# A change to a kernel

A Trainium2 kernel in Tile. Each change is traced through the code before it is run; then its result is given, and at the end why.

## The inputs

From the reference program:

~~~python
D_MODEL = 1024
BATCH = 1
SEQ = 512
DEPTH = 2
GRID_W = 64
HEAD_DIM = 64
N_HEADS_TOTAL = D_MODEL // HEAD_DIM
A_HEADS = N_HEADS_TOTAL // 4
B_Q_HEADS = N_HEADS_TOTAL // 2
B_KV_HEADS = B_Q_HEADS // 4
C_HEADS = N_HEADS_TOTAL // 4
A_WIDTH = A_HEADS * HEAD_DIM
B_Q_WIDTH = B_Q_HEADS * HEAD_DIM
B_KV_WIDTH = B_KV_HEADS * HEAD_DIM
C_WIDTH = C_HEADS * HEAD_DIM
N_BRANCH = 3
IN_SPLIT_SIZES = (A_WIDTH, A_WIDTH, A_WIDTH, B_Q_WIDTH, B_KV_WIDTH, B_KV_WIDTH,
                  C_WIDTH, C_WIDTH, C_WIDTH, N_BRANCH * D_MODEL)
IN_WIDTH = 3 * A_WIDTH + B_Q_WIDTH + 2 * B_KV_WIDTH + 3 * C_WIDTH + N_BRANCH * D_MODEL
A_PATTERNS = ((128, 1), (512, 4), (2048, 16))
C_WIN_ROWS = 8
C_WIN_COLS = 16
Q_BLOCK = 128
ROPE_THETA = 10000.0
D_FF = 3 * D_MODEL
CONV_WIDTH = 3
EPS = 1e-6
NEG_INF = -1e30
kernel_name = 'hybrid_gated_dilated_axial_neighborhood_encoder'
_drawn_inputs = setup_inputs
def setup_inputs(seed: int = 0) -> dict:
    key = jax.random.key(seed)
    ks = jax.random.split(key, 16)
    f32 = jnp.float32
    def nrm(k, shape, scale):
        return jax.random.normal(k, shape, f32) * scale
    kb = jax.random.split(ks[5], 3)
    w_branch = jnp.concatenate([
        nrm(kb[0], (DEPTH, A_WIDTH, D_MODEL), A_WIDTH ** -0.5),
        nrm(kb[1], (DEPTH, B_Q_WIDTH, D_MODEL), B_Q_WIDTH ** -0.5),
        nrm(kb[2], (DEPTH, C_WIDTH, D_MODEL), C_WIDTH ** -0.5)], axis=1)
    return {
        'x': nrm(ks[0], (BATCH, SEQ, D_MODEL), 1.0),
        'w_in': nrm(ks[1], (DEPTH, D_MODEL, IN_WIDTH), D_MODEL ** -0.5),
        'b_gate': nrm(ks[2], (DEPTH, N_BRANCH * D_MODEL), 0.1),
        'qk_gain': 1.0 + nrm(ks[3], (DEPTH, N_BRANCH, 2, HEAD_DIM), 0.05),
        'rel_pos_bias': nrm(ks[4], (DEPTH, C_HEADS, 2 * C_WIN_ROWS - 1, 2 * C_WIN_COLS - 1), 0.5),
        'w_branch': w_branch,
        'w_out': nrm(ks[6], (DEPTH, D_MODEL, D_MODEL), D_MODEL ** -0.5),
        'norm_mix': 1.0 + nrm(ks[7], (DEPTH, D_MODEL), 0.05),
        'norm_ffn': 1.0 + nrm(ks[8], (DEPTH, D_MODEL), 0.05),
        'w_up': nrm(ks[9], (DEPTH, D_MODEL, 2 * D_FF), D_MODEL ** -0.5),
        'conv_w': nrm(ks[10], (DEPTH, CONV_WIDTH, 2 * D_FF), CONV_WIDTH ** -0.5),
        'conv_b': nrm(ks[11], (DEPTH, 2 * D_FF), 0.02),
        'w_down': nrm(ks[12], (DEPTH, D_FF, D_MODEL), D_FF ** -0.5),
    }
def setup_inputs(seed=0):
    import zlib
    import numpy as np
    out = dict(_drawn_inputs(seed))
    spreads = {}
    factors = {'b_gate': 7.395, 'qk_gain': 4.835, 'norm_mix': 3.452}
    for name, (base, spread) in spreads.items():
        noise = np.random.default_rng([zlib.crc32(name.encode()), seed]).standard_normal(out[name].shape)
        drawn = base * np.exp(spread * noise) if base else spread * noise
        out[name] = __import__('jax').numpy.asarray(drawn.astype(out[name].dtype))
    for name, factor in factors.items():
        out[name] = (out[name] * factor).astype(out[name].dtype)
    return out
~~~

## The kernel

This version passes the check below.

~~~python
from contextlib import ExitStack
import numpy as np
import concourse.bacc as bacc
import concourse.bass as bass
import concourse.tile as tile
from concourse import mybir
from concourse.bass_utils import run_bass_kernel_spmd
from concourse._compat import with_exitstack
F32 = mybir.dt.float32
F32R = mybir.dt.float32r
I32 = mybir.dt.int32
AF = mybir.ActivationFunctionType
ALU = mybir.AluOpType
AX = mybir.AxisListType
PSUM = bass.MemoryType.PSUM
SEQ, D, DFF, DEPTH = 512, 1024, 3072, 2
KD = D // 128
KF = DFF // 128
EPS = 1e-6
BIG = 1e30
NSMALL = 3 * 48 + 48 + 24 + 8 + 8
GRID = np.arange(SEQ).reshape(8, 4, 16).transpose(1, 0, 2).reshape(SEQ)
QA, KA, VA = 0, 256, 512
QB, KB, VB = 768, 1280, 1408
QC, KC, VC = 1536, 1792, 2048
GATE = 2304
@with_exitstack
def encoder(
    ctx: ExitStack,
    tc: tile.TileContext,
    xT: bass.AP,
    w: bass.AP,
    small: bass.AP,
    gains: bass.AP,
    rpb: bass.AP,
    bias_a: bass.AP,
    mask_c: bass.AP,
    rope: bass.AP,
    ident_d: bass.AP,
    out: bass.AP,
):
    nc = tc.nc
    pool = lambda name, **kw: ctx.enter_context(tc.tile_pool(name=name, bufs=1, **kw))
    const = pool("const")
    wpool = pool("wpool")
    res = pool("res")
    ps_acc = pool("ps_acc", space=PSUM)
    ps_s = pool("ps_s", space=PSUM)
    uid = [0]
    def nm(s):
        uid[0] += 1
        return f"{s}_{uid[0]}"
    params = const.tile([128, DEPTH, NSMALL], F32, name="params")
    nc.gpsimd.dma_start(out=params, in_=small)
    ident = const.tile([128, 128], F32, name="ident")
    x_all = res.tile([128, KD, SEQ], F32, name="x_all")
    x = [x_all[:, j] for j in range(KD)]
    for a, b in ((0, 1), (1, 2), (2, 4), (4, 8)):
        nc.scalar.dma_start(out=x_all[:, a:b], in_=xT[:, a:b, :])
    nc.gpsimd.dma_start(out=ident, in_=ident_d)
    ones = const.tile([128, 1], F32, name="ones")
    nc.vector.memset(ones, 1.0)
    maskc = const.tile([128, 112], F32, name="maskc")
    nc.gpsimd.dma_start(out=maskc, in_=mask_c)
    granule = [0]
    def next_w():
        i = granule[0]
        granule[0] += 1
        with tc.high_priority(offset=4000):
            src = wpool.tile([128, 512], F32, tag="raw", bufs=4, name=nm("raw"))
            nc.sync.dma_start(out=src, in_=w[i // 2][:, i % 2, :])
            hi = wpool.tile([128, 512], F32R, tag="whi", bufs=3, name=nm("whi"))
            nc.scalar.copy(hi, src)
            lo = wpool.tile([128, 512], F32R, tag="wlo", bufs=3, name=nm("wlo"))
            nc.vector.tensor_tensor(out=lo, in0=src, in1=hi.bitcast(F32), op=ALU.subtract)
        return hi, lo
    def urgent():
        return tc.high_priority(offset=1000)
    def soon():
        return tc.high_priority(offset=1200)
    def mm3(ps, lh, ll, rh, rl, first, last):
        nc.tensor.matmul(ps, lhsT=lh, rhs=rh, start=first, stop=False)
        nc.tensor.matmul(ps, lhsT=lh, rhs=rl, start=False, stop=False)
        nc.tensor.matmul(ps, lhsT=ll, rhs=rh, start=False, stop=last)
    def feature_group(nk, rhs, evac):
        ps = []
        def step(k):
            if k == 0:
                ps.extend(ps_acc.tile([128, 512], F32, tag="acc", bufs=5, name=nm("acc")) for _ in range(4))
            wh, wl = next_w()
            rh, rl = rhs(k)
            for m in range(4):
                s = slice(m * 128, (m + 1) * 128)
                mm3(ps[m], wh[:, s], wl[:, s], rh, rl, k == 0, k == nk - 1)
                if k == nk - 1:
                    with urgent():
                        evac(m, ps[m])
        return [lambda k=k: step(k) for k in range(nk)]
    def token_group(lhs, width, evac):
        ps = []
        per = 512 // width
        def step(g):
            if g == 0:
                ps.extend(ps_acc.tile([128, 512], F32, tag="acc", bufs=5, name=nm("acc")) for _ in range(4))
            wh, wl = next_w()
            for b in range(4):
                t = slice(b * 128, (b + 1) * 128)
                o = ps[b][:, :width]
                for j in range(per):
                    k = g * per + j
                    c = slice(j * width, (j + 1) * width)
                    xh, xl = lhs(k)
                    nc.tensor.matmul(o, lhsT=xh[:, t], rhs=wh[:, c], start=k == 0, stop=False)
                    nc.tensor.matmul(o, lhsT=xh[:, t], rhs=wl[:, c], start=False, stop=False)
                    nc.tensor.matmul(o, lhsT=xl[:, t], rhs=wh[:, c], start=False, stop=k == KD - 1)
                if g == KD // per - 1:
                    with urgent():
                        evac(b, o)
        return [lambda g=g: step(g) for g in range(KD // per)]
    def run(steps):
        for f in steps:
            f()
    def weave(steps, fill, lead=0):
        run(fill[:lead])
        rest, done, n = fill[lead:], 0, len(steps)
        for i, f in enumerate(steps):
            f()
            upto = (i + 1) * len(rest) // n
            run(rest[done:upto])
            done = upto
    def normed(xs, g, tag, p):
        hs, ls = [], []
        for j in range(KD):
            h = p.tile([128, SEQ], F32R, tag=tag, bufs=2 * KD, name=nm("xh"))
            nc.scalar.activation(out=h, in_=xs[j], func=AF.Copy, scale=g[:, j : j + 1])
            l = p.tile([128, SEQ], F32R, tag=tag, bufs=2 * KD, name=nm("xl"))
            nc.vector.scalar_tensor_tensor(
                out=l, in0=xs[j], scalar=g[:, j : j + 1], in1=h.bitcast(F32), op0=ALU.mult, op1=ALU.subtract
            )
            hs.append(h)
            ls.append(l)
        return hs, ls
    def rsqrt_mean(out, ss, n, width, p):
        x = p.tile([128, 32], F32, tag="nx", bufs=2, name=nm("nx"))[:, :width]
        t = p.tile([128, 32], F32, tag="nt", bufs=2, name=nm("nt"))[:, :width]
        guess = out.bitcast(I32)
        nc.vector.tensor_scalar(out=x, in0=ss, scalar1=1.0 / n, scalar2=EPS, op0=ALU.mult, op1=ALU.add)
        nc.vector.tensor_scalar(
            out=guess, in0=x.bitcast(I32), scalar1=1, scalar2=None, op0=ALU.logical_shift_right
        )
        nc.vector.tensor_scalar(out=guess, in0=guess, scalar1=-1, scalar2=0x5F3759DF, op0=ALU.mult, op1=ALU.add)
        for _ in range(3):
            nc.vector.tensor_tensor(out=t, in0=out, in1=out, op=ALU.mult)
            nc.vector.scalar_tensor_tensor(out=t, in0=t, scalar=-0.5, in1=x, op0=ALU.mult, op1=ALU.mult)
            nc.vector.scalar_tensor_tensor(out=out, in0=t, scalar=1.5, in1=out, op0=ALU.add, op1=ALU.mult)
    def rms(xs, p, acc_tag, sq_tag):
        acc = p.tile([128, SEQ], F32, tag=acc_tag, bufs=1, name=nm("ssacc"))
        for j in range(KD):
            if j == 0:
                nc.scalar.activation(out=acc, in_=xs[0], func=AF.Square)
                continue
            sq = p.tile([128, SEQ], F32, tag=sq_tag, bufs=3, name=nm("sq"))
            nc.scalar.activation(out=sq, in_=xs[j], func=AF.Square)
            nc.vector.tensor_tensor(out=acc, in0=acc, in1=sq, op=ALU.add)
        col = const.tile([128, 8], F32, tag="rcol", bufs=2, name=nm("rcol"))
        rb = const.tile([128, SEQ], F32, tag="rb", bufs=1, name=nm("rb"))
        def columns():
            ps = ps_s.tile([128, 512], F32, tag="b", bufs=3, name=nm("ss"))
            for b in range(4):
                nc.tensor.matmul(
                    ps[:, b : b + 1], lhsT=acc[:, b * 128 : (b + 1) * 128], rhs=ones, start=True, stop=True
                )
            rsqrt_mean(col[:, 0:4], ps[:, 0:4], D, 4, const)
        def rows():
            pb = ps_s.tile([128, 512], F32, tag="b", bufs=3, name=nm("rbp"))
            for b in range(4):
                nc.tensor.transpose(pb[:, b * 128 : (b + 1) * 128], col[:, b : b + 1].to_broadcast([128, 128]), ident)
            nc.scalar.copy(rb, pb)
        return columns, rows, col, rb
    for l in range(DEPTH):
        sm = params[:, l]
        cw = sm[:, 0:144].rearrange("p (c t) -> p c t", c=3)
        cb = sm[:, 144:192]
        bg = sm[:, 192:216]
        g_mix = sm[:, 216:224]
        g_ffn = sm[:, 224:232]
        nc.vector.tensor_scalar(out=bg, in0=bg, scalar1=0.5, scalar2=None, op0=ALU.mult)
        with ExitStack() as actx:
            at = actx.enter_context(tc.tile_pool(name=f"att{l}", bufs=1, reuse_waits="tile"))
            xh, xl = normed(x, g_mix, "A", res)
            columns, rows, rcol, rb = rms(x, at, "o", "qT")
            gn = at.tile([128, 3, 2, 2, 64], F32, tag="gn", name=nm("gn"))
            nc.scalar.dma_start(
                out=gn.rearrange("p a b c d -> p (a b c d)"), in_=gains[l : l + 1, :].to_broadcast([128, 768])
            )
            for br, s in ((0, -0.125), (1, 0.125), (2, -0.125)):
                nc.vector.tensor_scalar(
                    out=gn[:, br, 0], in0=gn[:, br, 0], scalar1=s, scalar2=None, op0=ALU.mult
                )
            def rope_table(br):
                raw_t = at.tile([128, 2, 4, 64], F32, tag="tmp", bufs=2, name=nm("rope_raw"))
                nc.scalar.dma_start(out=raw_t, in_=rope[:, br])
                t = at.tile([128, 2, 2, 4, 64], F32, tag="rope", name=nm("rope"))
                for qk in range(2):
                    for cs in range(2):
                        nc.gpsimd.tensor_tensor(
                            out=t[:, qk, cs],
                            in0=raw_t[:, cs],
                            in1=gn[:, br, qk, cs][:, None, :].to_broadcast([128, 4, 64]),
                            op=ALU.mult,
                        )
                return t
            rt_b = rope_table(1)
            merged = [at.tile([128, SEQ], F32, tag="merged", bufs=8, name=nm("mg")) for _ in range(8)]
            lhs = lambda k: (xh[k], xl[k])
            def headnorm(Q, nh, finish):
                ss = at.tile([128, 4, nh], F32, tag="hss", bufs=2, name=nm("hss"))
                r = at.tile([128, 4, nh], F32, tag="rq", bufs=2, name=nm("rq"))
                def step(b):
                    sq = at.tile([128, nh * 64], F32, tag="tmp", bufs=2, name=nm("hsq"))
                    nc.scalar.activation(out=sq, in_=Q[:, b], func=AF.Square)
                    nc.vector.tensor_reduce(
                        out=ss[:, b], in_=sq.rearrange("p (h d) -> p h d", d=64), axis=AX.X, op=ALU.add
                    )
                    if b < 3:
                        return
                    rsqrt_mean(
                        r.rearrange("p b h -> p (b h)"), ss.rearrange("p b h -> p (b h)"), 64, 4 * nh, at
                    )
                    for c in range(4):
                        Qv = Q[:, c].rearrange("p (h d) -> p h d", d=64)
                        nc.vector.tensor_tensor(
                            out=Qv, in0=Qv, in1=r[:, c, :, None].to_broadcast([128, nh, 64]), op=ALU.mult
                        )
                        finish(c)
                return step
            def rotate(Q, table, ns, nh):
                w_ = ns * nh * 64
                m = at.tile([128, 512], F32, tag="tmp", bufs=2, name=nm("m"))
                mv = m[:, :w_].rearrange("p (s h d) -> p s h d", s=ns, d=64)
                Qv = Q.rearrange("p (s h d) -> p s h d", s=ns, d=64)
                for a, b in ((0, 32), (32, 0)):
                    nc.gpsimd.tensor_tensor(
                        out=mv[:, :, :, a : a + 32],
                        in0=Qv[:, :, :, b : b + 32],
                        in1=table(1)[:, :, None, a : a + 32].to_broadcast([128, ns, nh, 32]),
                        op=ALU.mult,
                    )
                nc.vector.tensor_tensor(
                    out=Qv, in0=Qv, in1=table(0)[:, :, None, :].to_broadcast([128, ns, nh, 64]), op=ALU.mult
                )
                nc.vector.tensor_tensor(out=Q, in0=Q, in1=m[:, :w_], op=ALU.add)
            def put_v(v, b, src):
                s = src.rearrange("p (h d) -> p h d", d=64)
                hi = v[:, b, :, 0:64]
                nc.scalar.activation(out=hi, in_=s, func=AF.Copy, scale=rcol[:, b : b + 1])
                nc.vector.scalar_tensor_tensor(
                    out=v[:, b, :, 64:128],
                    in0=s,
                    scalar=rcol[:, b : b + 1],
                    in1=hi.bitcast(F32),
                    op0=ALU.mult,
                    op1=ALU.subtract,
                )
            def turned(Q, c):
                tp = ps_s.tile([128, 512], F32, tag="b", bufs=3, name=nm("tpq"))
                for b in range(4):
                    nc.tensor.transpose(tp[:, b * 128 : (b + 1) * 128], Q[:, b, c : c + 128], ident)
                return tp
            def q_stack(tp, odd):
                qT = at.tile([128, 512], F32R, tag="qT", bufs=3, name=nm("qT"))
                src = tp[64 * odd : 64 * odd + 64, :]
                nc.scalar.copy(qT[0:64], src)
                nc.vector.tensor_tensor(out=qT[64:128], in0=src, in1=qT[0:64].bitcast(F32), op=ALU.subtract)
                return qT
            def k_stack(tp, odd):
                kh = at.tile([128, 512], F32R, tag="kT", bufs=6, name=nm("kh"))
                kl = at.tile([128, 512], F32R, tag="kT", bufs=6, name=nm("kl"))
                src = tp[64 * odd : 64 * odd + 64, :]
                for i in range(2):
                    nc.scalar.copy(kh[64 * i : 64 * i + 64], src)
                for i in range(2):
                    nc.vector.tensor_tensor(
                        out=kl[64 * i : 64 * i + 64], in0=src, in1=kh[0:64].bitcast(F32), op=ALU.subtract
                    )
                return kh, kl
            def scores(hd, b):
                kb = hd["blocks"](b)
                n = 128 * len(kb)
                win = slice(kb[0] * 128, kb[0] * 128 + n)
                qs = slice(b * 128, (b + 1) * 128)
                ps = ps_s.tile([128, 512], F32, tag="b", bufs=3, name=nm("s"))
                s = ps[:, :n]
                kT = hd["kT"]
                nc.tensor.matmul(s, lhsT=hd["qT"][:, qs], rhs=kT[0][:, win], start=True, stop=False)
                nc.tensor.matmul(s, lhsT=hd["qT"][:, qs], rhs=kT[1][:, win], start=False, stop=True)
                m = at.tile([128, 1], F32, tag="m", bufs=4, name=nm("m"))
                den = at.tile([128, 1], F32, tag="den", bufs=4, name=nm("den"))
                rden = at.tile([128, 1], F32, tag="rden", bufs=4, name=nm("rden"))
                p_ = at.tile([128, 512], F32, tag="p", bufs=3, name=nm("p"))
                p = p_[:, :n]
                with soon():
                    if hd["bias"] is None:
                        nc.vector.tensor_reduce(out=m, in_=s, axis=AX.X, op=ALU.max, negate=True)
                        nc.scalar.activation(out=p, in_=s, func=AF.Exp, bias=m, scale=1.0, accum_out=den)
                    else:
                        nc.vector.tensor_tensor_reduce(
                            out=p, in0=s, in1=hd["bias"](b), op0=ALU.add, op1=ALU.min,
                            scale=1.0, scalar=3e38, accum_out=m,
                        )
                        nc.scalar.activation(out=p, in_=p, func=AF.Exp, bias=m, scale=-1.0, accum_out=den)
                with soon():
                    nc.vector.reciprocal(out=rden, in_=den)
                    nc.vector.tensor_scalar(out=p, in0=p, scalar1=rden, scalar2=None, op0=ALU.mult)
                hd["p", b] = p
            def turn(hd, b):
                kb = hd["blocks"](b)
                if b % 2 == 0:
                    for t in ("th", "tl"):
                        hd[t] = at.tile([128, 4, 256], F32R, tag=t, bufs=1, name=nm(t))
                p = hd.pop(("p", b))
                tp = ps_s.tile([128, 512], F32, tag="b", bufs=3, name=nm("tpp"))
                for i in range(len(kb)):
                    nc.tensor.transpose(tp[:, i * 128 : (i + 1) * 128], p[:, i * 128 : (i + 1) * 128], ident)
                v_ = tp[:, : 128 * len(kb)].rearrange("p (k q) -> p k q", q=128)
                sl = (slice(None), slice(kb[0], kb[-1] + 1), slice(b % 2 * 128, b % 2 * 128 + 128))
                with soon():
                    nc.scalar.copy(hd["th"][sl], v_)
                    nc.vector.tensor_tensor(out=hd["tl"][sl], in0=v_, in1=hd["th"][sl].bitcast(F32), op=ALU.subtract)
            def values(hd, b0):
                if b0 == 0:
                    hd["po"] = ps_s.tile([128, 512], F32, tag="b", bufs=3, name=nm("po"))
                both = [set(hd["blocks"](b)) for b in (b0, b0 + 1)]
                keys = sorted(both[0] | both[1], key=lambda k: (not (k in both[0] and k in both[1]), k))
                for i, kk in enumerate(keys):
                    q = slice(0 if kk in both[0] else 128, 256 if kk in both[1] else 128)
                    o = hd["po"][:, b0 * 128 + q.start : b0 * 128 + q.stop]
                    vk = hd["v"][:, kk, hd["vh"], :]
                    nc.tensor.matmul(o, lhsT=vk, rhs=hd["th"][:, kk, q], start=i == 0, stop=False)
                    nc.tensor.matmul(o, lhsT=vk, rhs=hd["tl"][:, kk, q], start=False, stop=i == len(keys) - 1)
                if b0 == 2:
                    po, odd = hd["po"], hd["h"] % 2
                    if odd == 0:
                        hd["o"] = at.tile([128, 512], F32, tag="o", bufs=1, name=nm("o"))
                    o = hd["o"] if odd == 0 else hd["prev"]["o"]
                    t = at.tile([64, 512], F32, tag="tmp", bufs=2, name=nm("osh"))
                    nc.scalar.copy(t, po[64:128, :])
                    nc.vector.tensor_tensor(out=o[64 * odd : 64 * odd + 64, :], in0=po[0:64, :], in1=t, op=ALU.add)
                    if odd:
                        hd["outs"].append(split_o(o))
            def attention(heads, group=1):
                n = 4 * len(heads)
                def prepare(h, what):
                    pair = heads[h : h + 2]
                    if what == "bias":
                        if pair[0]["bias_prep"] is not None:
                            pair[0]["bias"] = pair[0]["bias_prep"]()
                    elif what == "k":
                        if pair[0]["kc"] is None:
                            return
                        tp = turned(pair[0]["K"], pair[0]["kc"])
                        for i in range(2):
                            kT = k_stack(tp, i)
                            for hd in heads[h + i * group : h + i * group + group]:
                                hd["kT"] = kT
                    else:
                        tp = turned(pair[0]["Q"], pair[0]["qc"])
                        for i, hd in enumerate(pair):
                            hd["qT"] = q_stack(tp, i)
                def slot(s):
                    nxt = s // 8 * 8 + 8
                    def first():
                        if s < n:
                            scores(heads[s // 4], s % 4)
                    def second():
                        t = s - 1
                        if t >= 2 and t % 2 == 0:
                            values(heads[(t - 2) // 4], (t - 2) % 4)
                        if 0 <= t < n:
                            turn(heads[t // 4], t % 4)
                        if nxt < n and s % 8 in (4, 6):
                            prepare(nxt // 4, {4: "k", 6: "q"}[s % 8])
                        if s % 4 == 1 and s // 4 + 1 < len(heads):
                            prepare(s // 4 + 1, "bias")
                    return [first, second]
                for a, b in zip(heads, heads[1:]):
                    b["prev"] = a
                steps = [lambda w=w: prepare(0, w) for w in ("bias", "k", "q")]
                for s in range(n + 2):
                    steps += slot(s)
                return steps
            def split_o(o):
                h = at.tile([128, 512], F32R, tag="oT", bufs=8, name=nm("oh"))
                l_ = at.tile([128, 512], F32R, tag="oT", bufs=8, name=nm("ol"))
                nc.scalar.copy(h, o)
                nc.gpsimd.tensor_tensor(out=l_, in0=o, in1=h.bitcast(F32), op=ALU.subtract)
                return h, l_
            def gates(br):
                gs = []
                def evac(g, m, ps):
                    t = at.tile([128, 512], F32, tag="gate", bufs=8, name=nm("gate"))
                    nc.vector.tensor_tensor(out=t, in0=ps, in1=rb, op=ALU.mult)
                    j = br * 8 + g * 4 + m
                    nc.scalar.activation(out=t, in_=t, func=AF.Tanh, bias=bg[:, j : j + 1], scale=0.5)
                    gs.append(t)
                return gs, [feature_group(KD, lhs, lambda m, ps, g=g: evac(g, m, ps)) for g in range(2)]
            def branch_out(os_, n, gs, first):
                def evac(g, m, ps):
                    j = g * 4 + m
                    if first:
                        nc.vector.scalar_tensor_tensor(
                            out=merged[j], in0=gs[j], scalar=1.0, in1=ps, op0=ALU.add, op1=ALU.mult
                        )
                    else:
                        nc.vector.scalar_tensor_tensor(
                            out=gs[j], in0=gs[j], scalar=1.0, in1=ps, op0=ALU.add, op1=ALU.mult
                        )
                        nc.gpsimd.tensor_tensor(out=merged[j], in0=merged[j], in1=gs[j], op=ALU.add)
                r = []
                for g in range(2):
                    r += feature_group(n, lambda k: os_[k], lambda m, ps, g=g: evac(g, m, ps))
                return r
            def copy_q(Q, b, ps):
                if b % 2:
                    nc.vector.tensor_scalar(out=Q, in0=ps, scalar1=rcol[:, b : b + 1], scalar2=None, op0=ALU.mult)
                else:
                    nc.scalar.activation(out=Q, in_=ps, func=AF.Copy, scale=rcol[:, b : b + 1])
            Qc = at.tile([128, 4, 512], F32, tag="Q", bufs=2, name=nm("Qc"))
            def gain_c(b):
                v_ = Qc[:, b].rearrange("p (s h d) -> p s h d", s=2, d=64)
                nc.gpsimd.tensor_tensor(
                    out=v_, in0=v_, in1=gn[:, 2, :, 0][:, :, None, :].to_broadcast([128, 2, 4, 64]), op=ALU.mult
                )
            norm_c = headnorm(Qc, 8, gain_c)
            def ev_c(b, ps):
                copy_q(Qc[:, b], b, ps)
                norm_c(b)
            proj_c = token_group(lhs, 512, ev_c)
            vC = at.tile([128, 4, 4, 128], F32R, tag="vac", bufs=1, name=nm("vC"))
            vB = at.tile([128, 4, 2, 128], F32R, tag="vb", bufs=1, name=nm("vB"))
            Qk = at.tile([128, 4, 128], F32, tag="Qk", bufs=1, name=nm("Qk"))
            norm_k = headnorm(Qk, 2, lambda b: rotate(Qk[:, b], lambda cs: rt_b[:, 1, cs, b][:, None, :], 1, 2))
            def ev_v(b, ps):
                put_v(vC, b, ps[:, 0:256])
                put_v(vB, b, ps[:, 384:512])
                copy_q(Qk[:, b], b, ps[:, 256:384])
                norm_k(b)
            proj_v = token_group(lhs, 512, ev_v)
            def bias_c(h):
                T = at.tile([128, 8, 48], F32, tag="T", bufs=1, name=nm("T"))
                nc.scalar.dma_start(out=T.rearrange("p a u -> p (a u)"), in_=rpb[l, h])
                bc = at.tile([128, 7, 128], F32, tag="bias", bufs=2, name=nm("bc"))
                off = 0
                for u0, nk in ((16, 2), (0, 3), (0, 2)):
                    nc.gpsimd.tensor_tensor(
                        out=bc[:, off : off + nk, :].rearrange("p k (r c) -> p k r c", c=16),
                        in0=maskc[:, off * 16 : (off + nk) * 16]
                        .rearrange("p (k c) -> p k c", c=16)[:, :, None, :]
                        .to_broadcast([128, nk, 8, 16]),
                        in1=T[:, :, u0 : u0 + nk * 16].rearrange("p r (k c) -> p k r c", c=16),
                        op=ALU.subtract,
                    )
                    off += nk
                f = bc.rearrange("p k c -> p (k c)")
                return lambda b: (f[:, 0:256], f[:, 256:640], f[:, 256:640], f[:, 640:896])[b]
            def head(h, Q, qc, K, kc, v, vh, outs, blocks=lambda b: range(4), bias=None, prep=None):
                return dict(
                    h=h, Q=Q, qc=qc, K=K, kc=kc, v=v, vh=vh, outs=outs, blocks=blocks,
                    bias=bias, bias_prep=prep,
                )
            Qb = at.tile([128, 4, 512], F32, tag="Q", bufs=2, name=nm("Qb"))
            norm_b = headnorm(Qb, 8, lambda b: rotate(Qb[:, b], lambda cs: rt_b[:, 0, cs, b][:, None, :], 1, 8))
            def ev_b(b, ps):
                copy_q(Qb[:, b], b, ps)
                norm_b(b)
            proj_b = token_group(lhs, 512, ev_b)
            oC = []
            near = lambda b: range(max(0, b - 1), min(4, b + 2))
            heads_c = [
                head(h, Qc, h * 64, Qc, 256 + h * 64, vC, h, oC, blocks=near, prep=lambda h=h: bias_c(h))
                for h in range(4)
            ]
            gC, gate_c = gates(2)
            run(proj_c[:5] + [columns] + proj_c[5:7] + [rows] + proj_c[7:])
            weave(attention(heads_c), proj_v + proj_b + gate_c[0], lead=7)
            rt_a = {}
            bias_a_ = []
            def prep_a():
                rt_a[0] = rope_table(0)
                for i in range(2):
                    t = at.tile([128, 2, 512], F32, tag="bias", bufs=2, name=nm("bias_a"))
                    nc.scalar.dma_start(out=t, in_=bias_a[:, 2 * i : 2 * i + 2, :])
                    bias_a_.extend((t[:, 0], t[:, 1]))
            Qa = at.tile([128, 4, 512], F32, tag="Q", bufs=2, name=nm("Qa"))
            norm_a = headnorm(Qa, 8, lambda b: rotate(Qa[:, b], lambda cs: rt_a[0][:, :, cs, b], 2, 4))
            def ev_a(b, ps):
                if b == 0:
                    prep_a()
                copy_q(Qa[:, b], b, ps)
                norm_a(b)
            proj_a = token_group(lhs, 512, ev_a)
            oB = []
            heads_b = [head(h, Qb, h * 64, Qk, None if h else 0, vB, h // 4, oB) for h in range(8)]
            gB, gate_b = gates(1)
            weave(
                attention(heads_b, group=4),
                gate_c[1] + branch_out(oC, 2, gC, True) + gate_b[0] + proj_a + gate_b[1],
            )
            vA = at.tile([128, 4, 4, 128], F32R, tag="vac", bufs=1, name=nm("vA"))
            proj_va = token_group(lhs, 256, lambda b, ps: put_v(vA, b, ps))
            oA = []
            heads_a = [
                head(h, Qa, h * 64, Qa, 256 + h * 64, vA, h, oA, bias=lambda b: bias_a_[b]) for h in range(4)
            ]
            gA, gate_a = gates(0)
            fill = proj_va + branch_out(oB, 4, gB, False) + gate_a[0] + gate_a[1]
            weave(attention(heads_a), fill[:-2], lead=2)
            run(fill[-2:])
            run(branch_out(oA, 2, gA, False))
            mh, ml = [], []
            for j in range(8):
                h_ = res.tile([128, 512], F32R, tag="A", bufs=16, name=nm("mh"))
                nc.scalar.activation(out=h_, in_=merged[j], func=AF.Copy, scale=0.5)
                l_ = res.tile([128, 512], F32R, tag="A", bufs=16, name=nm("ml"))
                nc.vector.scalar_tensor_tensor(
                    out=l_, in0=merged[j], scalar=0.5, in1=h_.bitcast(F32), op0=ALU.mult, op1=ALU.subtract
                )
                mh.append(h_)
                ml.append(l_)
        with ExitStack() as fctx:
            ff = fctx.enter_context(tc.tile_pool(name=f"ffn{l}", bufs=1, reuse_waits="tile"))
            xm = [ff.tile([128, SEQ], F32, tag="xm", bufs=8, name=nm("xm")) for _ in range(8)]
            nat = lambda a: a.rearrange("p (b r c) -> p r b c", b=4, r=8)
            strip = lambda a: a.rearrange("p (r b c) -> p b r c", b=4, r=8)
            def ev_out(g, m, ps):
                j = g * 4 + m
                nc.vector.tensor_tensor(
                    out=xm[j].rearrange("p (r b c) -> p r b c", b=4, r=8),
                    in0=ps.rearrange("p (r b c) -> p r b c", b=4, r=8),
                    in1=nat(x[j]),
                    op=ALU.add,
                )
            for g in range(2):
                run(feature_group(KD, lambda k: (nat(mh[k]), nat(ml[k])), lambda m, ps, g=g: ev_out(g, m, ps)))
            yh, yl = normed(xm, g_ffn, "xg2", ff)
            columns, rows, _, rb2 = rms(xm, ff, "ssacc", "us")
            for half in range(2):
                gh, gl = [], []
                for grp in range(6):
                    cur = {}
                    def ev_up(m, ps, grp=grp):
                        j = half * 12 + grp * 2 + m % 2 + (24 if m >= 2 else 0)
                        us = ff.tile([128, SEQ], F32, tag="us", bufs=3, name=nm("us"))
                        nc.vector.tensor_tensor(out=us, in0=ps, in1=rb2, op=ALU.mult)
                        t = ff.tile([128, SEQ], F32, tag="cv", bufs=5, name=nm("cv"))
                        nc.scalar.activation(
                            out=t, in_=us, func=AF.Identity, scale=cw[:, 1, j : j + 1], bias=cb[:, j : j + 1]
                        )
                        nc.vector.scalar_tensor_tensor(
                            out=t[:, 1:], in0=us[:, : SEQ - 1], scalar=cw[:, 0, j : j + 1], in1=t[:, 1:],
                            op0=ALU.mult, op1=ALU.add,
                        )
                        nc.vector.scalar_tensor_tensor(
                            out=t[:, : SEQ - 1], in0=us[:, 1:], scalar=cw[:, 2, j : j + 1], in1=t[:, : SEQ - 1],
                            op0=ALU.mult, op1=ALU.add,
                        )
                        if m < 2:
                            nc.scalar.activation(out=t, in_=t, func=AF.Gelu_apprx_tanh)
                            cur[m] = t
                        else:
                            u = cur[m - 2]
                            nc.vector.tensor_tensor(out=u, in0=u, in1=t, op=ALU.mult)
                            h_ = ff.tile([128, SEQ], F32R, tag="g", bufs=24, name=nm("gh"))
                            nc.scalar.copy(h_, u)
                            l_ = ff.tile([128, SEQ], F32R, tag="g", bufs=24, name=nm("gl"))
                            nc.vector.tensor_tensor(out=l_, in0=u, in1=h_.bitcast(F32), op=ALU.subtract)
                            gh.append(h_)
                            gl.append(l_)
                    steps = feature_group(KD, lambda k: (yh[k], yl[k]), ev_up)
                    if half == 0 and grp == 0:
                        steps = steps[:5] + [columns] + steps[5:7] + [rows] + steps[7:]
                    run(steps)
                def ev_down(g, m, ps):
                    j = g * 4 + m
                    if half == 0:
                        nc.vector.tensor_tensor(out=xm[j], in0=ps, in1=xm[j], op=ALU.add)
                    else:
                        nc.vector.tensor_tensor(
                            out=x[j].rearrange("p (b r c) -> p b r c", b=4, r=8),
                            in0=ps.rearrange("p (b r c) -> p b r c", b=4, r=8),
                            in1=strip(xm[j]),
                            op=ALU.add,
                        )
                        if l == DEPTH - 1:
                            nc.sync.dma_start(out=out[:, j, :], in_=x[j])
                view = (lambda a: a) if half == 0 else strip
                for g in range(2):
                    run(
                        feature_group(
                            12, lambda k: (view(gh[k]), view(gl[k])), lambda m, ps, g=g: ev_down(g, m, ps)
                        )
                    )
def feature_granules(wm, cols, rows):
    return [wm[r * 128 : (r + 1) * 128][:, cols] for r in rows]
def lay_weights(w_in, w_branch, w_out, w_up, w_down):
    gs = []
    c = lambda a, n: np.arange(a, a + n)
    for l in range(DEPTH):
        wi, wb, wo, wu, wd = w_in[l], w_branch[l], w_out[l], w_up[l], w_down[l]
        k8 = range(8)
        def gate(br, g):
            gs.extend(feature_granules(wi, c(GATE + br * D + g * 512, 512), k8))
        def branch(r0, n):
            for g in range(2):
                gs.extend(feature_granules(wb, c(g * 512, 512), range(r0, r0 + n)))
        gs += feature_granules(wi, np.concatenate([c(QC, 256), c(KC, 256)]), k8)
        gs += feature_granules(wi, np.concatenate([c(VC, 256), c(KB, 128), c(VB, 128)]), k8)
        gs += feature_granules(wi, c(QB, 512), k8)
        gate(2, 0)
        gate(2, 1)
        branch(6, 2)
        gate(1, 0)
        gs += feature_granules(wi, np.concatenate([c(QA, 256), c(KA, 256)]), k8)
        gate(1, 1)
        va = feature_granules(wi, c(VA, 256), k8)
        gs += [np.concatenate([va[2 * i], va[2 * i + 1]], axis=1) for i in range(4)]
        branch(2, 4)
        gate(0, 0)
        gate(0, 1)
        branch(0, 2)
        for g in range(2):
            gs.extend(feature_granules(wo, c(g * 512, 512), k8))
        for half in range(2):
            for grp in range(6):
                j = (half * 12 + grp * 2) * 128
                gs += feature_granules(wu, np.concatenate([c(j, 256), c(DFF + j, 256)]), k8)
            for g in range(2):
                gs += feature_granules(wd, c(g * 512, 512), range(half * 12, half * 12 + 12))
    n = len(gs)
    o = np.empty((n // 2, 128, 2, 512), gs[0].dtype)
    for i, a in enumerate(gs):
        o[i // 2, :, i % 2] = a
    return o
def tables():
    t = GRID
    d = np.abs(t[:, None] - t[None, :])
    n = (d <= 64).astype(np.int64) + ((d <= 256) & (d % 4 == 0)) + (d % 16 == 0)
    b = np.where(n > 0, -np.log(np.maximum(n, 1)), BIG).astype(np.float32)
    bias_a = np.ascontiguousarray(b.reshape(4, 128, SEQ).transpose(1, 0, 2))
    i = np.arange(128) % 16
    parts = []
    for blk, lo, n_ in ((0, 0, 2), (1, 0, 3), (3, 2, 2)):
        q = blk * 16 + i
        start = np.clip(q - 8, 0, 48)[:, None]
        kc = (lo * 16 + np.arange(n_ * 16))[None, :]
        parts.append(np.where((kc >= start) & (kc < start + 16), 0.0, BIG))
    mask_c = np.concatenate(parts, axis=1).astype(np.float32)
    def angles(pos, dim):
        inv = np.float32(10000.0) ** (-np.arange(0, dim, 2, dtype=np.float32) / np.float32(dim))
        return pos.astype(np.float32)[:, None] * inv.astype(np.float32)[None, :]
    a1 = angles(t, 64)
    a2 = np.concatenate([angles(t // 64, 32), angles(t % 64, 32)], axis=1)
    rope = np.empty((2, 2, SEQ, 64), np.float32)
    for j, a in enumerate((a1, a2)):
        cs, sn = np.cos(a.astype(np.float64)), np.sin(a.astype(np.float64))
        rope[j, 0] = np.concatenate([cs, cs], axis=1)
        rope[j, 1] = np.concatenate([-sn, sn], axis=1)
    rope = np.ascontiguousarray(rope.reshape(2, 2, 4, 128, 64).transpose(3, 0, 1, 2, 4))
    return bias_a, mask_c, rope, np.eye(128, dtype=np.float32)
def kernel(x, w_in, b_gate, qk_gain, rel_pos_bias, w_branch, w_out, norm_mix, norm_ffn, w_up, conv_w, conv_b, w_down):
    x, w_in, b_gate, qk_gain, rel_pos_bias, w_branch, w_out, norm_mix, norm_ffn, w_up, conv_w, conv_b, w_down = (
        np.asarray(a)
        for a in (
            x, w_in, b_gate, qk_gain, rel_pos_bias, w_branch, w_out, norm_mix, norm_ffn, w_up, conv_w, conv_b, w_down,
        )
    )
    bias_a, mask_c, rope, ident = tables()
    xT = np.ascontiguousarray(x[0].T[:, GRID].reshape(KD, 128, SEQ).transpose(1, 0, 2))
    per = lambda a: a.reshape(a.shape[0], -1, 128).transpose(2, 0, 1)
    small = np.ascontiguousarray(
        np.concatenate(
            [
                per(conv_w.reshape(DEPTH, -1)),
                per(conv_b),
                per(b_gate),
                per(norm_mix),
                per(norm_ffn),
            ],
            axis=2,
        )
    )
    swapped = np.concatenate([qk_gain[..., 32:], qk_gain[..., :32]], axis=-1)
    gains = np.ascontiguousarray(np.stack([qk_gain, swapped], axis=3).reshape(DEPTH, 768))
    r, i = np.arange(128)[:, None] // 16, np.arange(128)[:, None] % 16
    kr, u = np.arange(384)[None, :] // 48, np.arange(384)[None, :] % 48
    rpb = rel_pos_bias[:, :, kr - r + 7, np.clip(u - i - 1, 0, 30)]
    ins = {
        "xT": xT,
        "w": lay_weights(w_in, w_branch, w_out, w_up, w_down),
        "small": small,
        "gains": gains,
        "rpb": np.ascontiguousarray(rpb),
        "bias_a": bias_a,
        "mask_c": mask_c,
        "rope": rope,
        "ident_d": ident,
    }
    nc = bacc.Bacc("TRN2", target_bir_lowering=False, num_devices=1)
    args = {
        k: nc.dram_tensor(k, a.shape, mybir.dt.from_np(a.dtype), kind="ExternalInput").ap() for k, a in ins.items()
    }
    args["out"] = nc.dram_tensor("out", (128, KD, SEQ), F32, kind="ExternalOutput").ap()
    with tile.TileContext(nc) as tc:
        encoder(tc, **args)
    r = run_bass_kernel_spmd(nc, [ins], core_ids=[0])
    y = r.results[0]["out"].transpose(1, 0, 2).reshape(D, SEQ)
    res = np.empty((1, SEQ, D), y.dtype)
    res[0, GRID, :] = y.T
    return res
~~~

## The check

Each version is built for the chip and then run in the instruction-level simulator with its race detector on. The run must end, and the outputs must be finite and agree with the reference within bounds. A version can fail by a data race, a semaphore race, a deadlock, NaN or inf, wrong values, a read of memory that it has not written, or a refusal by the build. The simulator fills memory that was never written with NaN and refuses most reads of bytes that still belong to an earlier tile. Tile gives a tile its slot at its first write; tiles of one tag take their slots in the order in which the code first writes them, while other ready work may be reordered; a deadlock over slots is found when the kernel is built.

## Change 1, to the kernel above

~~~diff
--- before.py
+++ after.py
@@ -51,24 +51,35 @@
         uid[0] += 1
         return f"{s}_{uid[0]}"
     params = const.tile([128, DEPTH, NSMALL], F32, name="params")
-    nc.gpsimd.dma_start(out=params, in_=small)
+    nc.scalar.dma_start(out=params, in_=small)
     ident = const.tile([128, 128], F32, name="ident")
     x_all = res.tile([128, KD, SEQ], F32, name="x_all")
     x = [x_all[:, j] for j in range(KD)]
-    for a, b in ((0, 1), (1, 2), (2, 4), (4, 8)):
-        nc.scalar.dma_start(out=x_all[:, a:b], in_=xT[:, a:b, :])
     nc.gpsimd.dma_start(out=ident, in_=ident_d)
     ones = const.tile([128, 1], F32, name="ones")
     nc.vector.memset(ones, 1.0)
+    zeros = const.tile([128, SEQ], F32R, name="zeros", tag="rb", bufs=1)
+    nc.vector.memset(zeros.bitcast(F32), 0.0)
+    idle = ps_s.tile([128, 512], F32, tag="b", bufs=3, name="idle")
+    for _ in range(9):
+        nc.tensor.matmul(idle, lhsT=zeros[:, 0:128], rhs=zeros, start=True, stop=True)
     maskc = const.tile([128, 112], F32, name="maskc")
     nc.gpsimd.dma_start(out=maskc, in_=mask_c)
     granule = [0]
+    def load_w(i):
+        src = wpool.tile([128, 512], F32, tag="raw", bufs=4, name=nm("raw"))
+        nc.sync.dma_start(out=src, in_=w[i // 2][:, i % 2, :])
+        return src
+    early = []
+    for i in range(KD):
+        nc.sync.dma_start(out=x[i], in_=xT[:, i, :])
+        if i < 4:
+            early.append(load_w(i))
     def next_w():
         i = granule[0]
         granule[0] += 1
         with tc.high_priority(offset=4000):
-            src = wpool.tile([128, 512], F32, tag="raw", bufs=4, name=nm("raw"))
-            nc.sync.dma_start(out=src, in_=w[i // 2][:, i % 2, :])
+            src = early[i] if i < len(early) else load_w(i)
             hi = wpool.tile([128, 512], F32R, tag="whi", bufs=3, name=nm("whi"))
             nc.scalar.copy(hi, src)
             lo = wpool.tile([128, 512], F32R, tag="wlo", bufs=3, name=nm("wlo"))
@@ -535,13 +546,10 @@
             def ev_out(g, m, ps):
                 j = g * 4 + m
                 nc.vector.tensor_tensor(
-                    out=xm[j].rearrange("p (r b c) -> p r b c", b=4, r=8),
-                    in0=ps.rearrange("p (r b c) -> p r b c", b=4, r=8),
-                    in1=nat(x[j]),
-                    op=ALU.add,
+                    out=xm[j].rearrange("p (r b c) -> p r b c", b=4, r=8), in0=nat(ps), in1=nat(x[j]), op=ALU.add
                 )
             for g in range(2):
-                run(feature_group(KD, lambda k: (nat(mh[k]), nat(ml[k])), lambda m, ps, g=g: ev_out(g, m, ps)))
+                run(feature_group(KD, lambda k: (mh[k], ml[k]), lambda m, ps, g=g: ev_out(g, m, ps)))
             yh, yl = normed(xm, g_ffn, "xg2", ff)
             columns, rows, _, rb2 = rms(xm, ff, "ssacc", "us")
             for half in range(2):
@@ -587,17 +595,16 @@
                     else:
                         nc.vector.tensor_tensor(
                             out=x[j].rearrange("p (b r c) -> p b r c", b=4, r=8),
-                            in0=ps.rearrange("p (b r c) -> p b r c", b=4, r=8),
+                            in0=strip(ps),
                             in1=strip(xm[j]),
                             op=ALU.add,
                         )
                         if l == DEPTH - 1:
                             nc.sync.dma_start(out=out[:, j, :], in_=x[j])
-                view = (lambda a: a) if half == 0 else strip
                 for g in range(2):
                     run(
                         feature_group(
-                            12, lambda k: (view(gh[k]), view(gl[k])), lambda m, ps, g=g: ev_down(g, m, ps)
+                            12, lambda k: (gh[k], gl[k]), lambda m, ps, g=g: ev_down(g, m, ps)
                         )
                     )
 def feature_granules(wm, cols, rows):
~~~

### Trace

1. The hunks in order.
- Hunk 1a: the `params` DMA moves from the gpsimd queue to the scalar queue.
- Hunk 1b: the four scalar-queue loads of `x_all` go; eight sync-queue loads `x[i]` from `xT[:, i, :]` replace them.
- Hunk 1c: new `zeros` [128, 512] F32R in `const`, tag "rb", bufs=1, memset through an F32 bitcast; new `idle` in `ps_s`, tag "b", bufs=3; nine matmuls with start and stop set.
- Hunk 1d: `load_w` is split out; granules 0..3 are loaded into `early` (tag "raw", bufs=4); `next_w` takes `early[i]` for i < 4.
- Hunk 2: `ev_out` reads `nat(ps)`; the matmul rhs becomes plain `mh[k], ml[k]`.
- Hunk 3: `ev_down` reads `strip(ps)`; `view` goes; the rhs is plain `gh[k], gl[k]`.

2. The `params` load. Source `small` is float32 [128, 2, 232] and the tile is F32, so there is no cast. The Trainium skill, "DMA: Bandwidth & Descriptors", ties only cast and accumulate to the GpSimd queue, so a plain copy from ACT is legal. The first readers are `tensor_scalar(out=bg, in0=bg, ...)` and `normed(x, g_mix, ...)`. The kernel holds no hand-written semaphore; Tile draws the wait from the DMA's write to the tile. Closed.

3. The loads of `x`. `x[i]` is `x_all[:, i]`, [128, 512] F32; `xT[:, i, :]` has the same shape. Trips i = 0..7 cover all eight slices, as (0,1), (1,2), (2,4), (4,8) did. Each DMA is traced before `normed` and `rms` read `xs[j]`. No explicit wait left with the removed block. Every byte of `x_all` has a writer.

4. The early weights: can "raw" run out of slots? Trace order on sync: x0, w0, x1, w1, x2, w2, x3, w3, x4..x7. `if i < 4` gives four tiles for bufs=4, so none waits for a release, and x4..x7 need no raw slot. `load_w(4)` comes at step k=4 of `proj_c`; it needs `early[0]` free. Its readers are `nc.scalar.copy(hi, src)` and the `lo` subtract at k=0, whose whi/wlo slots are free then. whi tile 3 (k=3) needs whi tile 0 back, which the k=0 matmuls release once `xh[0]`, `xl[0]` exist, and these need only x0 and `params`. No cycle.

5. Granule index. `granule[0]` runs on across layers. i=0..3 give `early[i]` = `w[i//2][:, i%2, :]`, the same source as before; i=4 gives `w[2][:, 0]`; in layer 1 the index is far above 4, so `early` is never read twice. The sequence of weights is unchanged.

6. Tag "rb". `zeros` is 512×4 = 2048 bytes per partition, the size of `rb`, so SBUF does not grow. The slot is taken at the memset. The next tile of the tag is layer 0's `rb`, first written by `nc.scalar.copy(rb, pb)` in `rows`. It waits for the release of `zeros`, whose last reader is the ninth warm-up matmul. Those matmuls depend on the memset and a "b" slot only, neither of which depends on `rb`. `zeros` is not named after the loop, so no stale read follows.

7. Tag "b". `idle` is the first of the tag to be written and takes one of three banks; PSUM stays at 5 + 3 = 8 banks. It has no reader, so its release follows its nine writes. `ss` in `columns` and `rbp` in `rows` take the other two; `tpq` of `prepare(0, "k")` can take the bank back. All nine writers are full-array matmuls on TensorE. The Trainium skill, "TensorE: Matmul & The Clock Gate", states that matmuls start and end in program order, so the write-after-write is ordered. Each has `start=True`, so nothing accumulates onto unwritten PSUM, and 0×0 is finite. Later users of the bank open with `start=True` or a transpose: `scores`, `columns`, `values` (`start=i == 0`). The neighbour on TensorE is the first `proj_c` matmul, into an "acc" bank; no overlap.

8. Operand legality of the warm-up. lhsT [128, 128] and rhs [128, 512] are both F32R in SBUF; the output is 512 fp32, one bank. The memset writes all 2048 bytes before the first read. The open question is the producer: `zeros.bitcast(F32)` is written as F32 and consumed as F32R, while `hi` and `lo` are written with an F32R output. Whether the build demands an F32R-typed producer, the Trainium skill does not say. The values are 0.0, which any rounding leaves alone. The printed lines show no fault; a build risk remains.

9. Hunk 2 layout. Memory in strip order has index b·128 + r·16 + c; natural order has r·64 + b·16 + c, matching `GRID`. `mh` is in strip order like `x`. Before, the rhs `nat(mh)` streamed (r, b, c), so `ps` was natural. Now `ps` column n belongs to strip token n. `nat(ps)` at (r, b, c) reads column b·128 + r·16 + c, the same as `nat(x[j])`; the output view writes r·64 + b·16 + c. Test: (0,1,0) reads 128, writes 16, and GRID[128] = 16. (3,2,5) reads 309, writes 229. (7,3,15) reads 511, writes 511. All three views are [128, 8, 4, 16]. `xm` stays natural, as the convolution needs.

10. Hunk 3, half 0. `view` was the identity, so the matmul is the same; `xm[j] = ps + xm[j]`, both natural.

11. Hunk 3, half 1. `gh`, `gl` are natural, so `ps` is now natural. `strip(ps)` at (b, r, c) reads r·64 + b·16 + c, as `strip(xm[j])` does; the output view writes b·128 + r·16 + c. (1,0,0) reads 16, writes 128; (2,3,5) reads 229, writes 309; (3,7,15) reads and writes 511. `x` returns to strip order, which the host undoes with `res[0, GRID, :]`. A matmul treats columns independently, so the sums are unchanged.

12. Legality of the strided PSUM reads. Each `tensor_tensor` has one PSUM input, which is the limit in the Trainium skill, "PSUM — Partial Sum Buffer". Dim 0 remains the partition; later steps are 16, 64, 128 and 1 elements within a 512-element row, four-byte aligned. The read covers the same whole bank, behind the same `stop` matmul, so dependencies are as before. No remaining line uses `view`; `nat` and `strip` are both still defined above their uses.

13. Weighing. Slots in "raw", "rb" and "b" all release without a cycle, and both permutations move from the rhs to the evacuation exactly. The riskiest new access is the warm-up read of `zeros`, closed for data by `nc.vector.memset(zeros.bitcast(F32), 0.0)` and for the shared slot by the release before `nc.scalar.copy(rb, pb)`. What remains is a possible build refusal over the F32-written F32R operand, which no printed line shows. The version is expected to pass.

Verdict before the run: it passes the check (chance of passing: 77 in 100).

### Result

The version passed the check.

## Why change 1 passed

A near version read memory that it had not written, or went out of bounds:

~~~text
RuntimeError: Attempt to read data for sbuf tensor x_all_73 (id: 8) accessed memory that's uninitialized
~~~

From that version to this one:

~~~diff
--- before.py
+++ after.py
@@ -67,12 +67,18 @@
     nc.gpsimd.dma_start(out=maskc, in_=mask_c)
     granule = [0]
+    def load_w(i):
+        src = wpool.tile([128, 512], F32, tag="raw", bufs=4, name=nm("raw"))
+        nc.sync.dma_start(out=src, in_=w[i // 2][:, i % 2, :])
+        return src
+    early = []
+    for i in range(KD):
+        nc.sync.dma_start(out=x[i], in_=xT[:, i, :])
+        if i < 4:
+            early.append(load_w(i))
     def next_w():
         i = granule[0]
         granule[0] += 1
         with tc.high_priority(offset=4000):
-            src = wpool.tile([128, 512], F32, tag="raw", bufs=4, name=nm("raw"))
-            if i < KD:
-                nc.sync.dma_start(out=x_all[:, i], in_=xT[:, i, :])
-            nc.sync.dma_start(out=src, in_=w[i // 2][:, i % 2, :])
+            src = early[i] if i < len(early) else load_w(i)
             hi = wpool.tile([128, 512], F32R, tag="whi", bufs=3, name=nm("whi"))
             nc.scalar.copy(hi, src)
~~~

The easiest place to break is the moved load of `x`. Tile draws its dependencies from the order in which the code traces accesses, so a read waits only on a write traced before it. This rule comes from the code and the message, not from a skill page.

Here `for i in range(KD): nc.sync.dma_start(out=x[i], in_=xT[:, i, :])` stands before the layer loop. All eight slices of `x_all` therefore have a writer before `normed(x, g_mix, "A", res)` and `rms(x, at, "o", "qT")` read `xs[j]`.

The near version put the load inside `next_w` under `if i < KD`. `next_w` is first called when `run(proj_c[:5] + ...)` executes step 0, which is traced after `normed` and `rms`. Those reads had no earlier write to wait on, and the simulator reported that `x_all_73` was read uninitialized. The message does not name the reader. It is likely the `activation` on `xs[0]` in `normed` or `rms`. On a chip such a read could take stale SBUF bytes (not run).

The early weights fit because `if i < 4` gives four tiles for the four "raw" slots; x4..x7 on the sync queue need no "raw" slot.

The trace in hindsight. The forecast was right. Step 3 decided it: "Each DMA is traced before `normed` and `rms` read `xs[j]`" is the very order that the near version broke. 

The index checks of steps 9 and 11 recount: 128 to 16, 309 to 229, 511 to 511 and their inverses. The 5 + 3 = 8 banks of step 7 also recount. The result settles the open doubt of step 8: the build accepts `zeros` written through an F32 bitcast and read as an F32R operand. The result says nothing of the chip. No step rested on left-out lines.

To carry over. When an input load in a Tile kernel moves into a helper or closure, find where that helper is first called and check that the call is traced before the first read of the tile; where the helper is defined says nothing about that order.
